# A change to a kernel

A Trainium2 kernel in Tile for eight cores. Each change is traced through the code before it is run; then its result is given, and at the end why.

## The inputs

From the reference program:

~~~python
D_MODEL = 2048
BATCH = 1
SEQ = 512
DEPTH = 1
CHUNK = 64
Q_BLOCK = 128
SSM_WIDTH = 1024
SSM_GROUP = 16
SSM_GROUPS = SSM_WIDTH // SSM_GROUP
SSM_STATE = 64
ATTN_WIDTH = 1024
N_HEADS = 8
HEAD_DIM = ATTN_WIDTH // N_HEADS // 2
V_DIM = 2 * HEAD_DIM
IN_WIDTH = SSM_WIDTH + 3 * ATTN_WIDTH + 2 * D_MODEL
_FF_RAW = -(-8 * D_MODEL // 3)
D_FF = -(-_FF_RAW // 256) * 256
N_BUCKETS = 32
MAX_DISTANCE = 128
RMS_EPS = 1e-6
SUBLN_EPS = 1e-5
kernel_name = "hybrid_s5_diffattn_gated_block"
~~~

## The kernel

This version passes the check below. Parts that the changes do not touch are left out, as marked.

~~~python
import math
import ml_dtypes
import numpy as np
import concourse.bass as bass
from concourse import mybir
AF = mybir.ActivationFunctionType
ALU = mybir.AluOpType
AX = mybir.AxisListType
BF = mybir.dt.bfloat16
F32 = mybir.dt.float32
FH = mybir.dt.float16
GROUPS = [list(range(8))]
ALL = ("core_a", "core_b", "hbm")
MAGIC = float(1.5 * 2**23)
TWO_PI = 6.2831845
LAMBDA_INIT = 0.2
def input_shard_spec():
    return {
# ... lines 19 to 31 left out
        "rel_bias": (None, ALL),
# ... lines 33 to 36 left out
def _bucket(rel):
# ... lines 38 to 42 left out
    return ret + min(15, 8 + int(math.floor(math.log(n / 8) / math.log(16) * 8 + 1e-9)))
def _consts():
# ... lines 45 to 50 left out
    oh = np.zeros((32, 640), np.float32)
    for r in range(639):
        oh[_bucket(r - 511), r] = 1.0
    return c.astype(ml_dtypes.bfloat16), oh.astype(ml_dtypes.bfloat16)
def kernel(tc, ins, outs):
    nc = tc.nc
    V, S, G, T, SP = nc.vector, nc.scalar, nc.gpsimd, nc.tensor, nc.sync
    cnp, ohnp = _consts()
    cst_d = nc.inline_tensor(cnp, name="cst_tab")
    oh_d = nc.inline_tensor(ohnp, name="oh_tab")
    bias_d = nc.dram_tensor("bias_row", [1, 640], BF)
    pid_sp = SP.partition_id()
    ET = mybir.EngineType
    with (
        tc.sbuf_pool(name="wts", bufs=1) as wp,
        tc.sbuf_pool(name="mid", bufs=1) as mp,
        tc.psum_pool(name="ps", bufs=1) as pp,
    ):
        def mm(name, shape=(128, 512), dt=F32):
            return pp.tile(list(shape), dt, name=name, tag="mm", bufs=3)
        def pair(name, shape=(128, 2, 512), dt=F32):
            return pp.tile(list(shape), dt, name=name, tag="pair", bufs=2)
        def tp(name, shape=(128, 1024), dt=BF):
            return pp.tile(list(shape), dt, name=name, tag="tp", bufs=1)
        def W(shape, name, dt=BF):
            return wp.tile(list(shape), dt, name=name)
        def M(shape, name, dt=BF):
# ... lines 78 to 80 left out
        Wf = [W([128, 4, 1408], f"Wf{q}") for q in range(4)]
        early_cm = tc.sbuf_pool(name="early", bufs=1)
        ep = early_cm.__enter__()
        def E(shape, name, dt=BF, **kw):
            return ep.tile(list(shape), dt, name=name, **kw)
        def E8(shape, name, dt=BF):
            return ep.tile(list(shape), dt, name=name, tag="b8k", bufs=3)
        def E4(shape, name, dt=BF):
            return ep.tile(list(shape), dt, name=name, tag="b4k", bufs=1)
        def E2(shape, name, dt=F32):
            return ep.tile(list(shape), dt, name=name, tag="b2k", bufs=10)
        def E1(shape, name, dt=F32):
            return ep.tile(list(shape), dt, name=name, tag="b1k", bufs=8)
        tgate = E([128, 4, 512], "tgate")
        start_cm = tc.manual_schedule(engines={ET.SP, ET.Pool, ET.DVE, ET.Activation, ET.PE})
        start_cm.__enter__()
        xs = [E8([128, 2, 2048], f"xs{n}") for n in range(2)]
        xs = [xs[n // 2][:, n % 2] for n in range(4)]
        xv = ins["x"][0].rearrange("(n p) d -> p n d", p=128)
# ... lines 100 to 110 stand in the diff
        jvec = cst[:, 384:389]
        flipb = cst[:, 392:520]
        lam2 = E([128, 2, 4], "lam2")
        lst = E([128, 4], "lst")
        bin_ = E([128, 2, 4, 16], "bin_")
# ... lines 116 to 131 stand in the diff
        qkw = E([128, 2], "qkw")
        sublw = E([128, 1], "sublw")
        w2 = W([128, 2], "w2")
        xo = E2([128, 4, 256], "xo", BF)
        win = ins["w_in"][0]
        Wu = E4([128, 16, 128], "Wu")
        Wqkv = E([128, 16, 384], "Wqkv")
        Wgt = [E([128, 16, 256], f"Wgt{g}") for g in range(2)]
        Wgl = W([128, 8, 128], "Wgl")
        Wpa = W([128, 8, 256], "Wpa")
        Wps = W([128, 8, 256], "Wps")
        Wo = W([128, 16, 256], "Wo")
        def wcols(c0, n):
            return win[:, bass.ds(pid_sp * n + c0, n)].rearrange("(k p) c -> p k c", p=128)
# ... lines 146 to 151 stand in the diff
            col(qkw[d * 64:d * 64 + 64, 0:1], "q_norm_w")
        SP.dma_start(out=Wqkv[:, :, 128:256], in_=wcols(2048, 128))
        for d in range(2):
            col(qkw[d * 64:d * 64 + 64, 1:2], "k_norm_w")
        SP.dma_start(out=Wqkv[:, :, 256:384], in_=wcols(3072, 128))
        SP.dma_start(out=Wgt[0][:], in_=wcols(4096, 256))
        for i, nm in enumerate(("lambda_q1", "lambda_k1", "lambda_q2", "lambda_k2")):
            SP.dma_start(out=lam4[:, i], in_=ins[nm][0].partition_broadcast(128))
        SP.dma_start(out=Wgt[1][:], in_=wcols(6144, 256))
        col(sublw[:], "subln_w")
        col(bglu[:], "b_glu")
        SP.dma_start(out=w2[:], in_=ins["norm2_w"][0][bass.ds(pid_sp * 256, 256)].rearrange("(m p) -> p m", p=128))
        SP.dma_start(out=xo[:], in_=ins["x"][0][:, bass.ds(pid_sp * 256, 256)].rearrange("(n p) c -> p n c", p=128))
        SP.dma_start(out=Wgl[:], in_=ins["w_glu"][0].rearrange("(k p) c -> p k c", p=128))
        SP.dma_start(out=Wpa[:], in_=ins["w_proj_attn"][0].rearrange("(k p) c -> p k c", p=128))
        SP.dma_start(out=Wps[:], in_=ins["w_proj_ssm"][0].rearrange("(k p) c -> p k c", p=128))
        SP.dma_start(out=Wo[:], in_=ins["w_out"][0].rearrange("(k p) c -> p k c", p=128))
        def after(d, mark):
            if mark is not None:
                tc.add_manual_dep(d.ins, mark.ins.name, mybir.DependencyInfo(mybir.DependencyClass.Sync, mybir.DependencyReason.DATA), reason="load behind the exchange")
        def wf_load(q, part, mark=None):
            src = [ins[nm][0].rearrange("(k p) c -> p k c", p=128)[:, q * 4:q * 4 + 4] for nm in ("w_ffn_gate", "w_ffn_up")]
            if part == 0:
                after(SP.dma_start(out=Wf[q][:, :, 0:704], in_=src[0]), mark)
            else:
                after(SP.dma_start(out=Wf[q][:, :, 704:768], in_=src[1][:, :, 640:704]), mark)
                after(SP.dma_start(out=Wf[q][:, :, 768:1408], in_=src[1][:, :, 0:640]), mark)
        for q in range(2):
            for part in range(2):
                wf_load(q, part)
        onesf = W([128, 128], "onesf", F32)
        nhalf = W([128, 20], "nhalf", F32)
        w1f = W([128, 16], "w1f", F32)
# ... lines 185 to 191 stand in the diff
            junk = E2([128, 1024], f"junk{n}", BF)
            junk2 = E2([128, 1024], f"junkv{n}", BF)
# ... lines 194 to 222 stand in the diff
        Bj = E2([128, 4, 2, 4, 2, 16], "Bj", BF)
        Cj = E2([128, 4, 2, 4, 2, 16], "Cj", BF)
        Ck = E([128, 2, 4, 2, 16], "Ck")
        rho = E2([128, 4, 128], "rho", F32)
# ... lines 227 to 261 stand in the diff
        G.tensor_tensor(xx, lr, dt_, ALU.mult)
        G.tensor_tensor(ph, li, dt_, ALU.mult)
# ... lines 264 to 270 stand in the diff
        G.tensor_tensor(jx[:], xx.unsqueeze(2).to_broadcast([128, 4, 5]), jv, ALU.mult)
        G.tensor_tensor(ang[:, 0], ph.unsqueeze(2).to_broadcast([128, 4, 5]), jv, ALU.mult)
        G.tensor_scalar(ang[:, 1], ang[:, 0], 0.25, None, ALU.add)
        angr = E([128, 2, 4, 5], "angr", F32)
        G.tensor_scalar(angr[:], ang[:], MAGIC, MAGIC, ALU.add, ALU.subtract)
        G.tensor_tensor(ang[:], ang[:], angr[:], ALU.subtract)
        nr, t0, t1, den, fr, fi = sm("nr"), sm("t0"), sm("t1"), sm("den"), sm("fr"), sm("fi")
        G.tensor_tensor(t0, lr, lr, ALU.mult)
# ... lines 279 to 287 stand in the diff
        sc = E([128, 2, 4, 5], "sc", F32)
        S.activation(sc[:], ang[:], AF.Sin, scale=TWO_PI)
# ... lines 290 to 313 stand in the diff
        G.tensor_tensor(ei[:], mag[:], sc[:, 0], ALU.mult)
        G.tensor_scalar(t0, mag[:, :, 1], 1.0, None, ALU.add)
        G.tensor_tensor(t0, t0, th, ALU.mult)
        G.tensor_tensor(t0, t0, sc[:, 1, :, 1], ALU.mult)
        G.tensor_tensor(t1, sh, sh, ALU.mult)
        G.tensor_scalar(t1, t1, -2.0, None, ALU.mult)
        G.tensor_tensor(nr, t1, t0, ALU.add)
# ... lines 321 to 323 left out
        G.tensor_tensor(t0, t0, t1, ALU.add)
        G.tensor_tensor(fr, t0, den, ALU.mult)
        t2, t3 = sm("t2"), sm("t3")
        G.tensor_tensor(t2, ni, lr, ALU.mult)
        G.tensor_tensor(t3, nr, li, ALU.mult)
        G.tensor_tensor(t2, t2, t3, ALU.subtract)
        G.tensor_tensor(fi, t2, den, ALU.mult)
        bbr = E([128, 4, 16], "bbr", F32)
        bbi = E([128, 4, 16], "bbi", F32)
        u0 = E([128, 4, 16], "u0", F32)
        u1 = E([128, 4, 16], "u1", F32)
        frb = fr.unsqueeze(2).to_broadcast([128, 4, 16])
        fib = fi.unsqueeze(2).to_broadcast([128, 4, 16])
        G.tensor_tensor(u0[:], bin_[:, 0], frb, ALU.mult)
        G.tensor_tensor(u1[:], bin_[:, 1], fib, ALU.mult)
        G.tensor_tensor(bbr[:], u0[:], u1[:], ALU.subtract)
        G.tensor_tensor(u0[:], bin_[:, 1], frb, ALU.mult)
        G.tensor_tensor(u1[:], bin_[:, 0], fib, ALU.mult)
        G.tensor_tensor(bbi[:], u0[:], u1[:], ALU.add)
        qq = {t: [E([128, 4, 4, 16], f"q{z}{t}", F32) for z in range(2)] for t in "bc"}
        def cmul(eng, dst, ar, ai, j0, neg, tag, ri):
            q0, q1 = qq[tag]
            def bc(e):
                return e[:, :, j0:j0 + 4].rearrange("p s j -> p j s").unsqueeze(3).to_broadcast([128, 4, 4, 16])
            def ab(a):
                return a.unsqueeze(1).to_broadcast([128, 4, 4, 16])
            if ri == 0:
                eng.tensor_tensor(q0[:], ab(ar), bc(er), ALU.mult)
                eng.tensor_tensor(q1[:], ab(ai), bc(ei), ALU.mult)
            else:
                eng.tensor_tensor(q0[:], ab(ar), bc(ei), ALU.mult)
                if neg:
                    eng.tensor_scalar(q0[:], q0[:], -1.0, None, ALU.mult)
                eng.tensor_tensor(q1[:], ab(ai), bc(er), ALU.mult)
            for gl in range(2):
                hp = slice(gl * 64, gl * 64 + 64)
                eng.tensor_tensor(dst[hp, :, ri, :, gl], q0[hp], q1[hp], ALU.subtract if (neg or ri == 0) else ALU.add)
        qT = E([128, 512], "qT", FH)
        kT = E([128, 512], "kT", FH)
        vt = E([128, 4, 128], "vt")
        oT = E([128, 512], "oT")
        pqs, rqs, qks = {}, {}, {}
        def qkv_mm(n, k0, k1, c0=0, c1=384):
# ... lines 367 to 382 stand in the diff
            qks[n] = qk
        def qkv_tr(n):
            pt = tp(f"pqk{n}", (128, 2, 128), FH)
            for i in range(2):
                T.transpose(pt[:, i], qks[n][:, 2 * i:2 * i + 2].rearrange("p g d -> p (g d)"), identh[:])
# ... lines 388 to 393 stand in the diff
            for m in range(2):
# ... lines 395 to 400 stand in the diff
            l2 = E([128, 2], f"l2{n}", F32)
            for m in range(2):
                S.activation(P[:, m, 0:N], ps[:, m, 0:N], AF.Exp, bias=mx[:, m:m + 1], accum_out=l2[:, m:m + 1])
            Ps[n], l2s[n] = P, l2
        def at_diff(n):
            N = 128 * (n + 1)
# ... lines 407 to 409 left out
            V.scalar_tensor_tensor(cc[:], l2s[n][:, 0:1], nlam, rl[:, 1:2], ALU.mult, ALU.mult)
            Pd = E1([128, 512], f"Pd{n}", BF)
            V.scalar_tensor_tensor(Pd[:, 0:N], Ps[n][:, 1, 0:N], cc[:], Ps[n][:, 0, 0:N], ALU.mult, ALU.add)
            rls[n], Pds[n] = rl, Pd
        PTs, pos = {}, {}
        def at_tr(n):
            pt = tp(f"ppt{n}", (128, 4, 128), BF)
            for b in range(n + 1):
                T.transpose(pt[:, b], Pds[n][:, b * 128:(b + 1) * 128], identb)
            PTs[n] = E1([128, 4, 128], f"PT{n}", BF)
            S.activation(PTs[n][:, 0:n + 1], pt[:, 0:n + 1], AF.Copy)
        def at_pv(n):
            po = mm(f"po{n}", (128, 128))
            for b in range(n + 1):
                T.matmul(po[:], PTs[n][:, b], vt[:, b], start=(b == 0), stop=(b == n))
            oj = E1([128, 128], f"oj{n}", F32)
            so = E([128, 1], f"so{n}", F32)
            S.activation(oj[:], po[:], AF.Square, scale=rls[n][:, 0:1], accum_out=so[:])
            G.tensor_scalar(so[:], so[:], 1.0 / 128, 1e-5, ALU.mult, ALU.add)
            G.tensor_tensor(so[:], so[:], nhalf[:, 0:1], ALU.pow)
            pos[n] = (po, so)
        def at_nrm(n):
            po, so = pos[n]
            on = E1([128, 128], f"on{n}", BF)
            V.tensor_scalar(on[:], po[:], rls[n][:, 0:1], so[:], ALU.mult, ALU.mult)
            ons[n] = on
        def at_out(n):
            pt2 = tp(f"pot{n}", (128, 128), BF)
            T.transpose(pt2[:], ons[n][:], identb)
            V.tensor_scalar(oT[:, n * 128:(n + 1) * 128], pt2[:], subw, None, ALU.mult)
            if n % 2 == 1:
                ah = slice(n * 128 - 128, n * 128 + 128)
                gather(c1, 1 + n // 2, attnG[:, :, ah], oT[:, ah])
        pgs = {}
        def gate(h, g, k0=0, k1=16):
            ts = slice(h * 256, h * 256 + 256)
            if k0 == 0:
# ... lines 447 to 455 stand in the diff
                wf_load(2 + z // 2, z % 2, t)
        def pxo(m):
            pt = mm(f"pxo{m}", (128, 4, 128), BF)
# ... lines 459 to 492 stand in the diff
        pb = tp("pb", (128, 4, 2, 128), BF)
        for j in range(4):
            for r in range(2):
                T.transpose(pb[:, j, r], Bj[:, j, r].rearrange("p s g c -> p (s g c)"), identb)
        S.activation(BT[:], pb[:], AF.Copy)
        Km = E([128, 4, 128], "Km")
        k0 = E2([128, 128], "k0")
        pk = mm("pk", (128, 4, 128), F32)
        for j in range(4):
            for st in range(4):
# ... lines 503 to 511 stand in the diff
        V.tensor_copy(dcf, dcol[:])
        V.scalar_tensor_tensor(Km[:, 0], identb, dcf, k0[:], ALU.mult, ALU.add)
        va = E8([128, 2, 2, 4, 128], "va", F32)
        vb = E8([128, 2, 4, 2, 128], "vb", F32)
        vv = va[:, 0]
        mts = (va[:, 1].rearrange("p a (b c) t -> p (a b) c t", b=2), vb[:, 0])
        pbus = [pair(f"pbu{pr}") for pr in range(2)]
        for pr in range(2):
            for s2 in range(2):
                st = pr * 2 + s2
                rows = slice(32 * st, 32 * st + 32)
# ... lines 523 to 530 stand in the diff
            m = [mts[pr][:, z] for z in range(4)]
            V.tensor_tensor(m[0], br, cs[:, ss], ALU.mult)
            V.tensor_tensor(m[1], bi, sn[:, ss], ALU.mult)
            V.tensor_tensor(m[2], bi, cs[:, ss], ALU.mult)
# ... lines 535 to 544 stand in the diff
        G.tensor_scalar(ident2[:], identb, 2.0, None, ALU.mult)
        lt = E([128, 64], "lt", F32)
        ld = sm("ld", 2)
# ... lines 548 to 566 stand in the diff
        py = mm("py", (128, 4, 128))
# ... lines 568 to 574 stand in the diff
        rr4 = E8([128, 4, 4, 128], "rr4")
        r0, r1, r2, r3 = (rr4[:, z] for z in range(4))
        V.tensor_tensor(r0, ww[:, 0], cs, ALU.mult)
        V.tensor_tensor(r1, ww[:, 1], sn, ALU.mult)
        V.tensor_tensor(SS[:, 0], r0, r1, ALU.subtract)
# ... lines 580 to 585 stand in the diff
            for i in range(4):
# ... lines 587 to 592 stand in the diff
        S.activation(g0[:], py[:], AF.Square)
# ... lines 594 to 600 stand in the diff
        ygG = E8([128, 8, 512], "ygG")
        coll1 = tc.collective(replica_groups=GROUPS, sems=7,
                              shared_outs=[yG[:], attnG[:], ygG[:], mG[0][:], mG[1][:]])
        c1 = coll1.__enter__()
# ... lines 605 to 619 stand in the diff
        at_pv(1)
        at_diff(2)
# ... lines 622 to 627 stand in the diff
        at_pv(2)
        at_diff(3)
        yg = E([128, 512], "yg")
        tg = E([128, 512], "tg")
        def glu(h):
            ts = slice(h * 256, h * 256 + 256)
            pgl = mm(f"pgl{h}", (128, 256))
            for k in range(8):
                T.matmul(pgl[:], Wgl[:, k], yG[:, k, ts], start=(k == 0), stop=(k == 7))
            S.activation(tg[:, ts], pgl[:], AF.Tanh, scale=0.25, bias=hb[:])
            V.scalar_tensor_tensor(yg[:, ts], tg[:, ts], 1.0, y2[:, ts], ALU.add, ALU.mult)
            gather(c1, 3 + h, ygG[:, :, ts], yg[:, ts])
        ams = {}
        def proj_attn(h):
            ts = slice(h * 256, h * 256 + 256)
            ams[h] = [E1([128, 256], f"am{h}{m}", BF) for m in range(2)]
            for m in range(2):
                pa = mm(f"pa{h}{m}", (128, 256))
                for k in range(8):
                    T.matmul(pa[:], Wpa[:, k, m * 128:(m + 1) * 128], attnG[:, k, ts], start=(k == 0), stop=(k == 7))
                V.scalar_tensor_tensor(ams[h][m][:], tgate[:, 2 + m, ts], 1.0, pa[:], ALU.add, ALU.mult)
        def proj_ssm(h):
            ts = slice(h * 256, h * 256 + 256)
            mo = E1([128, 2, 256], f"mo{h}", BF)
            for m in range(2):
                pz = mm(f"pz{h}{m}", (128, 256))
                for k in range(8):
                    T.matmul(pz[:], Wps[:, k, m * 128:(m + 1) * 128], ygG[:, k, ts], start=(k == 0), stop=(k == 7))
                bm = E1([128, 256], f"bm{h}{m}", F32)
                V.scalar_tensor_tensor(bm[:], tgate[:, m, ts], 1.0, pz[:], ALU.add, ALU.mult)
                V.scalar_tensor_tensor(mo[:, m], bm[:], 0.25, ams[h][m][:], ALU.mult, ALU.add)
            gather(c1, 5 + h, mG[h][:].rearrange("p r m f -> p r (m f)"), mo[:].rearrange("p m f -> p (m f)"))
        glu(0)
        at_nrm(2)
        at_tr(3)
        glu(1)
        at_out(2)
        at_pv(3)
# ... lines 666 to 681 left out
        def L(shape, name, dt=BF, **kw):
# ... lines 683 to 697 left out
        def wout(h, m):
            ts = slice(h * 256, h * 256 + 256)
            pw = mm(f"pw{h}{m}", (128, 256))
            for k in range(16):
                T.matmul(pw[:], Wo[:, k, m * 128:(m + 1) * 128], mG[h][:, k // 2, k % 2], start=(k == 0), stop=(k == 15))
            xf = L([128, 256], f"xf{m}", F32)
            V.scalar_tensor_tensor(xf[:], pw[:], 0.5, x_ownT[:, m, ts], ALU.mult, ALU.add)
            V.tensor_scalar(pays[h][:, m * 256:(m + 1) * 256], xf[:], w2f[:, m:m + 1], None, ALU.mult)
            sqx[h, m] = L([128, 256], f"sqx{h}{m}", F32)
# ... lines 707 to 713 stand in the diff
            st = L([128, 4], f"st{h}")
            V.tensor_copy(st[:, 0:2], pst[:])
            V.tensor_tensor(st[:, 2:4], pst[:], st[:, 0:2], ALU.subtract)
            gather(c2, 2 + h, stG[h][:], st[:])
        dgb = {}
        def stat_use(h):
            sr = L([128, 2], f"sr{h}", F32)
            V.tensor_reduce(sr[:], stG[h][:].rearrange("p r (z i) -> p i z r", z=2), AX.XY, ALU.add)
            V.tensor_scalar(sr[:], sr[:], 1.0 / 2048, 1e-6, ALU.mult, ALU.add)
            G.tensor_tensor(sr[:], sr[:], nhalf[:, 0:2], ALU.pow)
            for i in range(2):
# ... lines 725 to 731 stand in the diff
            S.activation(rb2[h][:], prr[:], AF.Copy)
        wout(0, 0)
        wout(0, 1)
        gather(c2, 0, x2G[0][:], pays[0][:])
        wout(1, 0)
        stat_send(0)
        wout(1, 1)
        gather(c2, 1, x2G[1][:], pays[1][:])
        dsrc = ins["w_ffn_down"][0].rearrange("(r f) c -> r f c", r=8)
        def wd_load(r, mark):
            after(SP.dma_start(out=Wd[:, r], in_=dsrc[r, 0:640].rearrange("(j p) c -> p j c", p=128)), mark)
            after(SP.dma_start(out=WdH[r * 16:(r + 1) * 16], in_=dsrc[r, 640:704].rearrange("(a b) c -> b a c", a=4)), mark)
        inc = [0, 0]
        for h in range(2):
            ts = slice(h * 256, h * 256 + 256)
            for j in range(6):
                pf = mm(f"pf{h}{j}", (128, 2, 256))
# ... lines 749 to 751 left out
                us = L([128, 256], f"us{j % 2}", BF)
                tt = L([128, 256], f"tt{j % 2}", BF)
                hh = L([128, 256], f"hh{j % 2}", BF)
                if j < 5:
                    for z in range(2):
                        for k in range(16):
                            T.matmul(pf[:, z], Wf[k // 4][:, k % 4, z * 768 + j * 128:z * 768 + (j + 1) * 128],
# ... lines 759 to 761 left out
                else:
                    for k in range(16):
                        T.matmul(pf[:, 0], Wf[k // 4][:, k % 4, 640:768],
# ... lines 765 to 778 left out
                S.activation(tt[pz], gs[pz], AF.Tanh, scale=0.5)
                V.tensor_tensor(us[pz], up, ru, ALU.mult)
                V.scalar_tensor_tensor(hh[pz], tt[pz], 1.0, gs[pz], ALU.add, ALU.mult)
                V.tensor_tensor(hid[pz], hh[pz], us[pz], ALU.mult)
                if j < 5:
                    inc[h] += c2.remote_dma_broadcast_einops(hG[:, :, j, ts], hid[:], remote_sem=c2.sems[4 + h], repeat="R p f -> S p R f")
                else:
                    inc[h] += c2.remote_dma_broadcast_einops(hH[:, :, ts], hid[0:64], remote_sem=c2.sems[4 + h],
                                                             repeat="R (a b) f -> S (R b) a f", sizes={"a": 4, "b": 16})
            c2.wait_inc(c2.sems[4 + h], inc[h], acquire=[hG[:, :, :, ts], hH[:, :, ts]])
        si = 6
        for n in range(4):
            tn = slice(n * 128, n * 128 + 128)
            ob = L([128, 256], f"ob{n}")
            for c0, c1_ in ((0, 256),) if n < 3 else ((0, 128), (128, 256)):
                pd = mm(f"pd{n}{c0}", (128, 256))
                po = pd[:, 0:c1_ - c0]
                if c1_ - c0 == 256:
                    for m in range(2):
                        T.matmul(pd[:, m * 128:(m + 1) * 128], x2T[:, m, tn], ident2[:], start=(m == 0), stop=False, skip_group_check=True)
                else:
                    T.matmul(po, x2T[:, c0 // 128, tn], ident2[:], start=True, stop=False, skip_group_check=True)
                for j in range(5):
                    for r in range(8):
                        T.matmul(po, hG[:, r, j, tn], Wd[:, r, j, c0:c1_], start=False, stop=False, skip_group_check=True)
# ... lines 804 to 812 left out
~~~

## The check

Each version is built for the chip and then run in the instruction-level simulator with its race detector on. The run must end, and the outputs must be finite and agree with the reference within bounds. A version can fail by a data race, a semaphore race, a deadlock, NaN or inf, wrong values, a read of memory that it has not written, or a refusal by the build. The simulator fills memory that was never written with NaN and refuses most reads of bytes that still belong to an earlier tile. Tile gives a tile its slot at its first write; tiles of one tag take their slots in the order in which the code first writes them, while other ready work may be reordered; a deadlock over slots is found when the kernel is built.

## Change 1, to the kernel above

~~~diff
--- before.py
+++ after.py
@@ -100,11 +100,9 @@
         cst = W([128, 520], "cst")
         w1r = E([16, 128], "w1r")
         SP.dma_start(out=xs[0], in_=xv[:, 0])
+        S.dma_start(out=cst[:], in_=cst_d[:, :])
+        S.dma_start(out=w1r[:], in_=ins["norm1_w"][0].rearrange("(k p) -> k p", p=128))
         SP.dma_start(out=xs[1], in_=xv[:, 1])
-        SP.dma_start(out=cst[:], in_=cst_d[:, :])
-        SP.dma_start(out=w1r[:], in_=ins["norm1_w"][0].rearrange("(k p) -> k p", p=128))
-        SP.dma_start(out=xs[2], in_=xv[:, 2])
-        SP.dma_start(out=xs[3], in_=xv[:, 3])
         identb = cst[:, 0:128]
         kvec = cst[:, 128:256]
         mask32 = cst[:, 256:384]
@@ -116,16 +114,17 @@
         cin = E([128, 2, 2, 64], "cin")
         oh = E2([32, 640], "oh", BF)
         relb = E([32, 1], "relb")
+        for gl in range(2):
+            S.dma_start(out=lst[gl * 64:gl * 64 + 64], in_=ins["log_step"][0].rearrange("(st gl) -> gl st", gl=2)[gl].partition_broadcast(64))
         for i, nm in enumerate(("lam_re", "lam_im")):
             G.dma_start(out=lam2[:, i], in_=ins[nm][0].rearrange("(st gl) s -> (gl s) st", gl=2))
-        for gl in range(2):
-            G.dma_start(out=lst[gl * 64:gl * 64 + 64], in_=ins["log_step"][0].rearrange("(st gl) -> gl st", gl=2)[gl].partition_broadcast(64))
-        G.dma_start(out=relb[:], in_=ins["rel_bias"][:, :])
-        G.dma_start(out=oh[:], in_=oh_d[:, :])
         def bc_load(i):
             G.dma_start(out=bin_[:, i], in_=ins[("ssm_b_re", "ssm_b_im")[i]][0].rearrange("(st gl) s c -> (gl s) st c", gl=2))
             G.dma_start(out=cin[:, i, 0], in_=ins[("ssm_c_re", "ssm_c_im")[i]][0].rearrange("g c s -> (g c) s"))
         bc_load(0)
+        bc_load(1)
+        G.dma_start(out=relb[:], in_=ins["rel_bias"][:, :])
+        G.dma_start(out=oh[:], in_=oh_d[:, :])
         dcol = E([128, 1], "dcol")
         bglu = W([128, 1], "bglu")
         lam4 = E([128, 4, 64], "lam4")
@@ -146,6 +145,8 @@
         def col(t, nm):
             SP.dma_start(out=t, in_=ins[nm][0].rearrange("(p o) -> p o", o=1))
         SP.dma_start(out=Wu[:], in_=wcols(0, 128))
+        SP.dma_start(out=xs[2], in_=xv[:, 2])
+        SP.dma_start(out=xs[3], in_=xv[:, 3])
         col(dcol[:], "ssm_d")
         SP.dma_start(out=Wqkv[:, :, 0:128], in_=wcols(1024, 128))
         for d in range(2):
@@ -185,7 +186,8 @@
         V.memset(onesf[:], 1.0)
         V.memset(nhalf[:, 0:16], -0.5)
         V.memset(nhalf[:, 16:20], -1.0)
-        xT = E([128, 16, 512], "xT", FH)
+        xTh = [E([128, 16, 256], f"xT{h}", (BF, FH)[h]) for h in range(2)]
+        rb0 = E([128, 256], "rb0", F32)
         rstd1 = E([128, 4], "rstd1", F32)
         ss1 = E([128, 8], "ss1", F32)
         def squares(n):
@@ -194,29 +196,52 @@
             S.activation(junk[:], xs[n][:, 0:1024], AF.Square, accum_out=ss1[:, n:n + 1])
             V.tensor_tensor_reduce(junk2[:], xs[n][:, 1024:2048], xs[n][:, 1024:2048], 1.0, 0.0, ALU.mult, ALU.add,
                                    accum_out=ss1[:, 4 + n:5 + n])
+        mss = {}
         def stat(n):
-            ms = E([128, 1], f"ms{n}", F32)
-            V.tensor_tensor(ms[:], ss1[:, n:n + 1], ss1[:, 4 + n:5 + n], ALU.add)
-            V.tensor_scalar(ms[:], ms[:], 1.0 / 2048, 1e-6, ALU.mult, ALU.add)
-            G.tensor_tensor(rstd1[:, n:n + 1], ms[:], nhalf[:, 0:1], ALU.pow)
+            mss[n] = E([128, 1], f"ms{n}", F32)
+            V.tensor_scalar(mss[n][:], ss1[:, n:n + 1], ss1[:, 4 + n:5 + n], 2048.0 * 1e-6, ALU.add, ALU.add)
+            G.tensor_tensor(rstd1[:, n:n + 1], mss[n][:], nhalf[:, 0:1], ALU.pow)
         dgs = {}
         def diag(n):
-            dgs[n] = E([128, 128], f"dgx{n}")
+            dgs[n] = E1([128, 128], f"dgx{n}", BF if n >= 2 else F32)
             V.tensor_scalar(dgs[n][:], identb, rstd1[:, n:n + 1], None, ALU.mult)
-        def xpose(h, kgs):
-            for kg in kgs:
-                pt = (pair if kg in (2, 4, 7) else mm)(f"xt{h}{kg}", (128, 2, 256))[:]
-                for kk in range(2):
-                    k = kg * 2 + kk
-                    for i in range(2):
-                        T.matmul(pt[:, kk, i * 128:(i + 1) * 128], xs[2 * h + i][:, k * 128:(k + 1) * 128], dgs[2 * h + i][:], start=True, stop=True)
-                if kg % 2 == 0:
-                    for kk in range(2):
-                        k = kg * 2 + kk
-                        S.activation(xT[:, k, h * 256:(h + 1) * 256], pt[:, kk], AF.Copy, scale=w1f[:, k:k + 1])
-                else:
-                    V.tensor_tensor(xT[:, kg * 2:kg * 2 + 2, h * 256:(h + 1) * 256], pt,
-                                    w1f[:, kg * 2:kg * 2 + 2].unsqueeze(2).to_broadcast([128, 2, 256]), ALU.mult)
+        def evac(eng, h, k, n, src):
+            if eng is S:
+                for z in range(n):
+                    S.activation(xTh[h][:, k + z], src[:, z], AF.Copy, scale=w1f[:, k + z:k + z + 1])
+            else:
+                V.tensor_tensor(xTh[h][:, k:k + n], src, w1f[:, k:k + n].unsqueeze(2).to_broadcast([128, n, 256]), ALU.mult)
+        def xpose_raw():
+            pts = [(mm if kg < 3 else pair)(f"xr{kg}", (128, 4, 256), BF) for kg in range(4)]
+            for i in range(2):
+                for k in range(16):
+                    T.transpose(pts[k // 4][:, k % 4, i * 128:(i + 1) * 128], xs[i][:, k * 128:(k + 1) * 128], identb)
+            for kg in range(4):
+                evac(S, 0, kg * 4, 2, pts[kg][:, 0:2])
+                evac(V, 0, kg * 4 + 2, 2, pts[kg][:, 2:4])
+        def xpose_norm():
+            spans = {"A": (0, 4), "B": (4, 4), "C": (8, 2), "D": (10, 2), "E": (12, 2), "F": (14, 2)}
+            pts = {}
+            def mms(g, i):
+                k0, n = spans[g]
+                if g not in pts:
+                    pts[g] = (pair if n == 4 else mm)(f"xt{g}", (128, n, 256))
+                for z in range(n):
+                    T.matmul(pts[g][:, z, i * 128:(i + 1) * 128], xs[2 + i][:, (k0 + z) * 128:(k0 + z + 1) * 128], dgs[2 + i][:], start=True, stop=True)
+            def out(g, eng):
+                evac(eng, 1, spans[g][0], spans[g][1], pts[g][:])
+            for g in "CDEAB":
+                mms(g, 0)
+            for g in "CDEAB":
+                mms(g, 1)
+            out("C", V)
+            out("D", S)
+            mms("F", 0)
+            mms("F", 1)
+            out("E", V)
+            out("A", S)
+            out("B", V)
+            out("F", S)
         identh = W([128, 128], "identh", FH)
         ident2 = W([128, 128], "ident2")
         Hb = E([128, 512], "Hb")
@@ -227,35 +252,22 @@
         pu = tp("pu", (128, 512), F32)
         def u_half(h):
             for k in range(16):
-                T.matmul(pu[:, h * 256:(h + 1) * 256], Wu[:, k], xT[:, k, h * 256:(h + 1) * 256], start=(k == 0), stop=(k == 15))
+                T.matmul(pu[:, h * 256:(h + 1) * 256], Wu[:, k], xTh[h][:, k], start=(k == 0), stop=(k == 15))
         f = {}
         def sm(name, cols=4):
             f[name] = E([128, cols], "s_" + name, F32)
             return f[name][:]
+        dt_ = sm("dt")
+        pw1 = pair("pw1", (128, 16), BF)
+        T.transpose(pw1[:], w1r[:], identb[0:16, 0:16])
         squares(0)
-        stat(0)
-        squares(1)
-        prb = pair("prb")
-        T.matmul(prb[0:1, 0, :], relb[:], oh[:, 0:512], start=True, stop=True)
-        T.matmul(prb[0:1, 1, 0:128], relb[:], oh[:, 512:640], start=True, stop=True)
-        brow = E2([1, 640], "brow", BF)
-        S.activation(brow[:], prb[0:1].rearrange("p a b -> p (a b)")[:, 0:640], AF.Copy)
-        pw1 = mm("pw1", (128, 16), BF)
-        T.transpose(pw1[:], w1r[:], identb[0:16, 0:16])
-        diag(0)
-        stat(1)
-        V.tensor_copy(w1f[:], pw1[:])
-        G.dma_start(out=bias_d[:, :], in_=brow[:])
-        bc_load(1)
-        diag(1)
-        squares(2)
-        stat(2)
+        V.tensor_scalar(w1f[:], pw1[:], math.sqrt(2048.0), None, ALU.mult)
+        S.activation(dt_, lst[:], AF.Exp)
         G.memset(Hb[64:128, 448:512], -1e30)
-        dt_ = sm("dt")
-        S.activation(dt_, lst[:], AF.Exp)
-        xpose(0, range(0, 4))
-        squares(3)
-        diag(2)
+        G.tensor_copy(identh[:], identb)
+        G.memset(Bj[:], 0.0)
+        G.memset(Ck[:], 0.0)
+        G.memset(Cj[:], 0.0)
         lr, li, xx, ph, rr = sm("lr"), sm("li"), sm("xx"), sm("ph"), sm("rr")
         G.tensor_scalar(lr, lam2[:, 0], -1e-4, None, ALU.min)
         G.tensor_copy(li, lam2[:, 1])
@@ -264,7 +276,6 @@
         G.tensor_scalar(ph, ph, 1.0 / (2 * math.pi), None, ALU.mult)
         G.tensor_scalar(rr, ph, MAGIC, MAGIC, ALU.add, ALU.subtract)
         G.tensor_tensor(ph, ph, rr, ALU.subtract)
-        stat(3)
         jx = E([128, 4, 5], "jx", F32)
         ang = E([128, 2, 4, 5], "ang", F32)
         jv = jvec.unsqueeze(1).to_broadcast([128, 4, 5])
@@ -279,9 +290,13 @@
         G.tensor_tensor(t1, li, li, ALU.mult)
         G.tensor_tensor(den, t0, t1, ALU.add)
         G.tensor_tensor(den, den, nhalf[:, 16:20], ALU.pow)
-        diag(3)
         mag = E([128, 4, 5], "mag", F32)
-        xpose(0, range(4, 8))
+        xpose_raw()
+        squares(1)
+        stat(0)
+        stat(1)
+        diag(0)
+        diag(1)
         S.activation(mag[:], jx[:], AF.Exp)
         th = sm("th")
         S.activation(th, xx, AF.Tanh, scale=0.5)
@@ -290,24 +305,28 @@
         sh = sm("sh")
         S.activation(sh, ph, AF.Sin, scale=TWO_PI / 2)
         u_half(0)
-        xpose(1, range(0, 8))
-        u_half(1)
+        prb = pair("prb")
+        T.matmul(prb[0:1, 0, :], relb[:], oh[:, 0:512], start=True, stop=True)
+        T.matmul(prb[0:1, 1, 0:128], relb[:], oh[:, 512:640], start=True, stop=True)
+        brow = E2([1, 640], "brow", BF)
+        S.activation(brow[:], prb[0:1].rearrange("p a b -> p (a b)")[:, 0:640], AF.Copy)
+        prx = mm("prx", (128, 256))
+        for i in range(2):
+            T.matmul(prx[:, i * 128:(i + 1) * 128], onesf[:], dgs[i][:], start=True, stop=True)
+        S.activation(rb0[:], prx[:], AF.Copy)
+        V.tensor_copy(cin[:, :, 1], cin[:, :, 0])
+        squares(2)
+        stat(2)
+        squares(3)
+        stat(3)
+        G.dma_start(out=bias_d[:, :], in_=brow[:])
+        diag(2)
+        ctf = E([128, 2, 4, 16], "ctf", F32)
+        diag(3)
+        xpose_norm()
         uT = E([128, 4, 128], "uT")
-        G.tensor_copy(identh[:], identb)
-        G.memset(Bj[:], 0.0)
-        G.memset(Ck[:], 0.0)
-        V.tensor_copy(cin[:, :, 1], cin[:, :, 0])
-        tang2 = E8([128, 2, 2, 4, 128], "tang2", F32)
-        tang, tangr = tang2[:, 0], tang2[:, 1]
-        for st in range(4):
-            V.tensor_scalar(tang[:, 0, st], kvec, ph[:, st:st + 1], None, ALU.mult)
-            V.tensor_scalar(tang[:, 1, st], kvec, ph[:, st:st + 1], 0.25, ALU.mult, ALU.add)
-        V.tensor_scalar(tangr, tang, MAGIC, MAGIC, ALU.add, ALU.subtract)
-        V.tensor_tensor(tang, tang, tangr, ALU.subtract)
-        S.activation(uT[:], pu[:].rearrange("p (k i) -> p i k", i=4), AF.Copy)
-        rot = E2([128, 2, 4, 128], "rot", BF)
-        S.activation(rot[:], tang, AF.Sin, scale=TWO_PI)
-        sn, cs = rot[:, 0], rot[:, 1]
+        def uview(ap):
+            return ap.rearrange("p (k i) -> p i k", i=4)
         er = E([128, 4, 5], "er", F32)
         ei = E([128, 4, 5], "ei", F32)
         G.tensor_tensor(er[:], mag[:], sc[:, 1], ALU.mult)
@@ -367,16 +386,19 @@
             if n not in pqs:
                 pqs[n] = mm(f"pq{n}", (128, 384))
             for k in range(k0, k1):
-                T.matmul(pqs[n][:, c0:c1], xT[:, k, n * 128:(n + 1) * 128], Wqkv[:, k, c0:c1], start=(k == 0), stop=(k == 15))
+                T.matmul(pqs[n][:, c0:c1], xTh[n // 2][:, k, (n % 2) * 128:(n % 2) * 128 + 128], Wqkv[:, k, c0:c1], start=(k == 0), stop=(k == 15))
         def qkv_stat(n):
             sq = E1([128, 4, 64], f"sq{n}", F32)
             S.activation(sq[:].rearrange("p g d -> p (g d)"), pqs[n][:, 0:256], AF.Square)
-            S.activation(vt[:, n], pqs[n][:, 256:384], AF.Copy)
             s4 = E([128, 4], f"s4{n}", F32)
             V.tensor_reduce(s4[:], sq[:], AX.X, ALU.add)
-            V.tensor_scalar(s4[:], s4[:], 1.0 / 64, 1e-6, ALU.mult, ALU.add)
+            eps = 1e-6 if n >= 2 else mse[:, n:n + 1]
+            V.tensor_scalar(s4[:], s4[:], 1.0 / 64, eps, ALU.mult, ALU.add)
             rqs[n] = E([128, 4], f"rq{n}", F32)
             G.tensor_tensor(rqs[n][:], s4[:], nhalf[:, 0:4], ALU.pow)
+        mse = E([128, 2], "mse", F32)
+        def v_out(n):
+            S.activation(vt[:, n], pqs[n][:, 256:384], AF.Copy, scale=rstd1[:, n:n + 1] if n < 2 else 1.0)
         def qkv_norm(n):
             qk = E1([128, 4, 64], f"qk{n}", FH)
             V.tensor_tensor(qk[:], pqs[n][:, 0:256].rearrange("p (g d) -> p g d", g=4), rqs[n][:].unsqueeze(2).to_broadcast([128, 4, 64]), ALU.mult)
@@ -388,6 +410,7 @@
             S.activation(qT[:, n * 128:(n + 1) * 128], pt[:, 0], AF.Copy)
             S.activation(kT[:, n * 128:(n + 1) * 128], pt[:, 1], AF.Copy, scale=kscale)
         Ps, l2s, rls, Pds, ons = {}, {}, {}, {}, {}
+        scs = {}
         def at_scores(n):
             N = 128 * (n + 1)
             ps = pair(f"ps{n}")
@@ -395,6 +418,10 @@
                 hp = slice(64 * m, 64 * m + 64)
                 T.matmul(ps[:, m, 0:N], flipb, Hb[:, 512 - N:512], start=True, stop=False)
                 T.matmul(ps[:, m, 0:N], qT[hp, n * 128:(n + 1) * 128], kT[hp, 0:N], start=False, stop=True)
+            scs[n] = ps
+        def at_max(n):
+            N = 128 * (n + 1)
+            ps = scs[n]
             mx = E([128, 2], f"mx{n}", F32)
             V.tensor_reduce(mx[:], ps[:, :, 0:N], AX.X, ALU.max, negate=True)
             P = E2([128, 2, 512], f"P{n}", BF)
@@ -447,9 +474,11 @@
                 pgs[h, g] = mm(f"pg{h}{g}", (128, 256))
             pg = pgs[h, g]
             for k in range(k0, k1):
-                T.matmul(pg[:], Wgt[g // 2][:, k, (g % 2) * 128:(g % 2) * 128 + 128], xT[:, k, ts], start=(k == 0), stop=(k == 15))
+                T.matmul(pg[:], Wgt[g // 2][:, k, (g % 2) * 128:(g % 2) * 128 + 128], xTh[h][:, k], start=(k == 0), stop=(k == 15))
             if k1 < 16:
                 return
+            if h == 0:
+                V.tensor_tensor(pg[:], pg[:], rb0[:], ALU.mult)
             t = S.activation(tgate[:, g, ts], pg[:], AF.Tanh, scale=0.5)
             if 3 <= h * 4 + g <= 6:
                 z = h * 4 + g - 3
@@ -459,34 +488,61 @@
             for n in range(4):
                 T.transpose(pt[:, n], xo[:, n, m * 128:(m + 1) * 128], identb)
             S.activation(x_ownT[:, m], pt[:].rearrange("p n t -> p (n t)"), AF.Copy)
+        for n in range(2):
+            V.tensor_scalar(mse[:, n:n + 1], mss[n][:], 1e-6, None, ALU.mult)
+        qkv_mm(0, 0, 16, 0, 128)
+        qkv_mm(1, 0, 16, 0, 128)
+        u_half(1)
+        pc = pair("pc", (128, 2, 128), BF)
+        for i in range(2):
+            T.transpose(pc[:, i], cin[:, i].rearrange("p d s -> p (d s)"), identb)
+        V.tensor_tensor(uT[:, :, 0:64], uview(pu[:, 0:256]), uview(rb0[:]), ALU.mult)
+        S.activation(uT[:, :, 64:128], uview(pu[:, 256:512]), AF.Copy)
+        tang2 = E8([128, 2, 2, 4, 128], "tang2", F32)
+        tang, tangr = tang2[:, 0], tang2[:, 1]
+        for st in range(4):
+            V.tensor_scalar(tang[:, 0, st], kvec, ph[:, st:st + 1], None, ALU.mult)
+            V.tensor_scalar(tang[:, 1, st], kvec, ph[:, st:st + 1], 0.25, ALU.mult, ALU.add)
+        V.tensor_scalar(tangr, tang, MAGIC, MAGIC, ALU.add, ALU.subtract)
+        V.tensor_tensor(tang, tang, tangr, ALU.subtract)
+        rot = E2([128, 2, 4, 128], "rot", BF)
+        S.activation(rot[:], tang, AF.Sin, scale=TWO_PI)
+        sn, cs = rot[:, 0], rot[:, 1]
         kscale = sm("kscale", 1)
         V.tensor_tensor(kscale, qkw[:, 0:1], qkw[:, 1:2], ALU.mult)
         V.tensor_scalar(kscale, kscale, 0.125, None, ALU.mult)
-        V.memset(Cj[:], 0.0)
-        pc = mm("pc", (128, 2, 128), BF)
-        for i in range(2):
-            T.transpose(pc[:, i], cin[:, i].rearrange("p d s -> p (d s)"), identb)
-        ctf = E([128, 2, 4, 16], "ctf", F32)
         for gl in range(2):
             hp = slice(gl * 64, gl * 64 + 64)
             pcv = pc[hp].rearrange("p i (st gl c) -> p i st gl c", gl=2, c=16)
             V.tensor_copy(ctf[hp], pcv[:, :, :, gl])
             V.tensor_copy(Ck[hp, 0, :, gl], ctf[hp, 0])
             V.tensor_scalar(Ck[hp, 1, :, gl], ctf[hp, 1], -1.0, None, ALU.mult)
-        qkv_mm(0, 0, 16, 0, 256)
-        qkv_mm(0, 0, 16, 256, 384)
+        cmul(G, Bj, bbr[:], bbi[:], 0, False, "b", 0)
+        G.dma_start(out=Hb[0:64], in_=bass.AP(bias_d, 0, [[1, 64], [1, 512]]))
+        G.dma_start(out=Hb[64:128, 0:448], in_=bass.AP(bias_d, 64, [[1, 64], [1, 448]]))
+        cmul(V, Bj, bbr[:], bbi[:], 0, False, "c", 1)
+        qkv_mm(2, 0, 16, 0, 128)
+        qkv_mm(0, 0, 16, 128, 256)
         qkv_stat(0)
-        cmul(G, Bj, bbr[:], bbi[:], 0, False, "b", 0)
-        cmul(V, Bj, bbr[:], bbi[:], 0, False, "c", 1)
-        qkv_mm(1, 0, 16)
+        qkv_mm(1, 0, 16, 128, 256)
         qkv_norm(0)
-        qkv_mm(2, 0, 8)
-        qkv_tr(0)
-        qkv_mm(2, 8, 16)
         qkv_stat(1)
         cmul(V, Cj, ctf[:, 0], ctf[:, 1], 1, True, "c", 0)
-        G.dma_start(out=Hb[0:64], in_=bass.AP(bias_d, 0, [[1, 64], [1, 512]]))
-        G.dma_start(out=Hb[64:128, 0:448], in_=bass.AP(bias_d, 64, [[1, 64], [1, 448]]))
+        qkv_mm(2, 0, 16, 128, 256)
+        qkv_norm(1)
+        qkv_stat(2)
+        cmul(G, Cj, ctf[:, 0], ctf[:, 1], 1, True, "b", 1)
+        qkv_mm(0, 0, 16, 256, 384)
+        qkv_tr(0)
+        v_out(0)
+        qkv_mm(1, 0, 16, 256, 384)
+        qkv_tr(1)
+        v_out(1)
+        qkv_mm(2, 0, 16, 256, 384)
+        qkv_norm(2)
+        v_out(2)
+        qkv_mm(3, 0, 16, 0, 256)
+        qkv_stat(3)
         G.tensor_copy(rho[:], mag[:, :, 4:5].to_broadcast([128, 4, 128]))
         G.memset(rho[:, :, 0:1], 0.0)
         BT = E2([128, 4, 2, 128], "BT", BF)
@@ -503,9 +559,8 @@
                 for r in range(2):
                     T.matmul(pk[:, j, st * 32:(st + 1) * 32], Bj[:, j, r].rearrange("p s g c -> p (s g c)"),
                              Ck[:, r, st].rearrange("p g c -> p (g c)"), start=(r == 0), stop=(r == 1))
-        qkv_norm(1)
-        qkv_mm(3, 0, 8)
-        qkv_tr(1)
+        qkv_mm(3, 0, 16, 256, 384)
+        v_out(3)
         V.tensor_tensor(k0[:], pk[:, 0], mask32, ALU.mult)
         V.tensor_tensor(Km[:, 1:4], pk[:, 1:4], mask32.unsqueeze(1).to_broadcast([128, 3, 128]), ALU.mult)
         dcf = sm("dcf", 1)
@@ -523,8 +578,6 @@
                 for r in range(2):
                     for i in range(4):
                         T.matmul(pbus[pr][:, s2, r * 128:(r + 1) * 128], BT[rows, 3 - i, r], uT[rows, i], start=(i == 0), stop=(i == 3))
-        qkv_stat(2)
-        cmul(V, Cj, ctf[:, 0], ctf[:, 1], 1, True, "c", 1)
         def mults(pr):
             ss = slice(pr * 2, pr * 2 + 2)
             br, bi = pbus[pr][:, :, 0:128], pbus[pr][:, :, 128:256]
@@ -535,10 +588,8 @@
             V.tensor_tensor(m[3], br, sn[:, ss], ALU.mult)
             V.tensor_tensor(vv[:, 0, ss], m[0], m[1], ALU.add)
             G.tensor_tensor(vv[:, 1, ss], m[2], m[3], ALU.subtract)
+        qkv_norm(3)
         mults(0)
-        qkv_norm(2)
-        qkv_mm(3, 8, 16)
-        qkv_stat(3)
         mults(1)
         gate(0, 0)
         qkv_tr(2)
@@ -548,19 +599,11 @@
         V.tensor_tensor_reduce(lt[:], lam4[:, 0], lam4[:, 1], 1.0, 0.0, ALU.mult, ALU.add, accum_out=ld[:, 0:1])
         V.tensor_tensor_reduce(lt[:], lam4[:, 2], lam4[:, 3], 1.0, 0.0, ALU.mult, ALU.add, accum_out=ld[:, 1:2])
         S.activation(ld, ld, AF.Exp)
-        nlam = sm("nlam", 1)
-        V.tensor_tensor(nlam, ld[:, 1:2], ld[:, 0:1], ALU.subtract)
-        V.tensor_scalar(nlam, nlam, LAMBDA_INIT, None, ALU.subtract)
-        subw = sm("subw", 1)
-        V.tensor_scalar(subw, sublw[:], 1.0 - LAMBDA_INIT, None, ALU.mult)
-        w2f = W([128, 2], "w2f", F32)
-        V.tensor_copy(w2f[:], w2[:])
-        hb = E([128, 1], "hb", F32)
-        V.tensor_scalar(hb[:], bglu[:], 0.5, None, ALU.mult)
         ww = E2([128, 2, 4, 128], "ww", BF)
         V.tensor_tensor_scan(ww[:, 0].rearrange("p s k -> p (s k)"), rho[:].rearrange("p s k -> p (s k)"),
                              vv[:, 0].rearrange("p s k -> p (s k)"), 0.0, ALU.mult, ALU.add)
         at_scores(0)
+        at_max(0)
         V.tensor_tensor_scan(ww[:, 1].rearrange("p s k -> p (s k)"), rho[:].rearrange("p s k -> p (s k)"),
                              vv[:, 1].rearrange("p s k -> p (s k)"), 0.0, ALU.mult, ALU.add)
         gate(0, 1, 0, 8)
@@ -568,7 +611,6 @@
         for j in range(4):
             T.matmul(py[:, j:4].rearrange("p i k -> p (i k)"), Km[:, j], uT[:, 0:4 - j].rearrange("p i k -> p (i k)"),
                      start=(j == 0), stop=False, skip_group_check=True)
-        qkv_norm(3)
         gate(0, 1, 8, 16)
         qkv_tr(3)
         SS = E2([128, 2, 4, 128], "SS", BF)
@@ -580,6 +622,15 @@
         V.tensor_tensor(r2, ww[:, 0], sn, ALU.mult)
         V.tensor_tensor(r3, ww[:, 1], cs, ALU.mult)
         V.tensor_tensor(SS[:, 1], r2, r3, ALU.add)
+        nlam = sm("nlam", 1)
+        V.tensor_tensor(nlam, ld[:, 1:2], ld[:, 0:1], ALU.subtract)
+        V.tensor_scalar(nlam, nlam, LAMBDA_INIT, None, ALU.subtract)
+        subw = sm("subw", 1)
+        V.tensor_scalar(subw, sublw[:], 1.0 - LAMBDA_INIT, None, ALU.mult)
+        w2f = W([128, 2], "w2f", F32)
+        V.tensor_copy(w2f[:], w2[:])
+        hb = E([128, 1], "hb", F32)
+        V.tensor_scalar(hb[:], bglu[:], 0.5, None, ALU.mult)
         at_diff(0)
         gate(0, 2)
         for st in range(4):
@@ -587,6 +638,7 @@
                 for r in range(2):
                     T.matmul(py[st * 32:(st + 1) * 32, i, 1:128], Cj[:, i, r, st].rearrange("p g c -> p (g c)"),
                              SS[:, r, st, 0:127], start=False, stop=(r == 1 and i == 3), skip_group_check=True)
+        at_tr(0)
         y2 = E([128, 512], "y2")
         g0 = E2([128, 4, 128], "g0", F32)
         g1 = E2([128, 4, 128], "g1", F32)
@@ -594,7 +646,6 @@
         V.tensor_scalar(g0[:], g0[:], 0.044715, 1.0, ALU.mult, ALU.add)
         V.tensor_tensor(g1[:], g0[:], py[:], ALU.mult)
         S.activation(g1[:], g1[:], AF.Tanh, scale=math.sqrt(2.0 / math.pi))
-        at_scores(1)
         gate(0, 3, 0, 8)
         yG = E8([128, 8, 512], "yG")
         attnG = E8([128, 8, 512], "attnG")
@@ -605,15 +656,17 @@
         def gather(c, i, dst, src, pat="R p f -> S p R f", acq=None, sizes=None):
             inc = c.remote_dma_broadcast_einops(dst, src, remote_sem=c.sems[i], repeat=pat, sizes=sizes)
             c.wait_inc(c.sems[i], inc, acquire=[acq if acq is not None else dst])
-        at_tr(0)
+        at_scores(1)
+        at_max(1)
+        at_pv(0)
         gate(0, 3, 8, 16)
         V.scalar_tensor_tensor(y2[:].rearrange("p (k i) -> p i k", i=4), g1[:], 1.0, py[:], ALU.add, ALU.mult)
         gather(c1, 0, yG[:], y2[:])
-        at_pv(0)
         at_diff(1)
         at_scores(2)
         gate(1, 0, 0, 8)
         at_nrm(0)
+        at_max(2)
         at_tr(1)
         gate(1, 0, 8, 16)
         at_out(0)
@@ -622,6 +675,7 @@
         at_scores(3)
         gate(1, 1, 0, 8)
         at_nrm(1)
+        at_max(3)
         at_tr(2)
         gate(1, 1, 8, 16)
         at_out(1)
@@ -707,7 +761,7 @@
             S.activation(sqx[h, m][:], xf[:], AF.Square)
             V.tensor_copy(x2T[:, m, ts], xf[:])
         def stat_send(h):
-            pst = tp(f"pst{h}", (128, 2), F32)
+            pst = pair(f"pst{h}", (128, 2), F32)
             for i in range(2):
                 for m in range(2):
                     T.matmul(pst[:, i:i + 1], sqx[h, m][:, i * 128:(i + 1) * 128], onesf[:, 0:1], start=(m == 0), stop=(m == 1))
@@ -725,7 +779,7 @@
                 dgb[h, i] = L([128, 128], f"dgb{i}", F32)
                 V.tensor_scalar(dgb[h, i][:], identb, sr[:, i:i + 1], None, ALU.mult)
         def stat_row(h):
-            prr = tp(f"prr{h}", (128, 256), F32)
+            prr = pair(f"prr{h}", (128, 256), F32)
             for i in range(2):
                 dg = dgb[h, i]
                 T.matmul(prr[:, i * 128:(i + 1) * 128], onesf[:], dg[:], start=True, stop=True)
~~~

### Trace

1. Hunks in diff order.
 - Loads: cst, w1r and lst move to the S queue; xs[2], xs[3] go behind Wu on SP; bc_load(1) precedes relb and oh.
 - xT (FH, 512 tokens) becomes xTh[0] (BF) and xTh[1] (FH), 256 tokens each; rb0 and mss appear.
 - rstd1 is now (ss + 2048e-6)^-0.5; w1f carries sqrt(2048).
 - dgx moves to tag b1k; xpose splits into xpose_raw and xpose_norm.
 - pw1 and pc move from mm to pair; prb, brow, identh and the Bj, Cj, Ck memsets move.
 - qkv_mm runs in column pieces; v_out and mse are new; gate multiplies by rb0 for h == 0.
 - at_scores splits off at_max; one Cj cmul moves from V to G.
 - nlam, subw, w2f, hb move later; at_tr(0) and at_pv(0) move earlier, at_scores(1) later.
 - pst and prr move from tp to pair.

2. Is the loading legal? xs, Wu and lam4 already arrive over SP into BF tiles without a cast. Lst on S would need log_step to be BF too. The Trainium skill (DMA page) ties a cast to GpSimd, so a float32 log_step would be refused. The spec lines are mostly left out; the one visible entry, `(None, ALL)`, names no dtype, and SP reads many inputs into BF tiles. A separate dtype for log_step is not shown. The partition_broadcast form is also used for lam4 on SP, and a strided last dim for w2. No fault shows.

3. Is the norm algebra right? Let ms = ss + 2048e-6, so rstd1 = ms^-0.5. True rstd = (ss/2048 + 1e-6)^-0.5 = sqrt(2048)·rstd1. w1f = w1·sqrt(2048), so half 1 gives x·rstd1·w1·sqrt(2048), which is correct. Half 0 holds x·w1·sqrt(2048) and lacks rstd1 per token. Each consumer of xTh[0] must add it:
 - u: `V.tensor_tensor(uT[:, :, 0:64], uview(pu[:, 0:256]), uview(rb0[:]), ALU.mult)`. uview of 256 tokens is [128, 4, 64]; k = t // 4 runs 0 to 63, matching columns 0:64. Half 1 fills 64:128.
 - gate: for h == 0, `pg` times rb0 after k1 == 16, before Tanh. Partial calls return earlier, so the product occurs once.
 - v: scale is rstd1[:, n] for n < 2; tokens lie on partitions there.
 - q, k: normalised q has mean(raw²)/ms + 1e-6, which equals (mean(raw²) + 1e-6·ms)/ms; mse = 1e-6·ms is that eps. The factor cancels in raw·rq.
 No consumer is missed among the printed lines.

4. Does rb0 hold rstd1 by token? dgx0 and dgx1 are F32 diagonals; ones.T @ diag gives prx[p, j] = rstd1_j. Copied by S to F32. Its first reads, uT and gate(0,0), come later. Magnitudes are harmless: raw values are about 45 times larger, in BF or fp32. BF in place of FH for half 0 costs 2 bits or so of mantissa, as in the other BF operands.

5. Are names and bytes ready? w1f is written after squares(0), before xpose_raw. `stat(0)` follows squares(0), diag follows stat. mss is filled before mse; mse is filled before qkv_stat(0). kscale is set before qkv_tr(0). ctf is declared before use and filled from pc before the Cj cmul. cin's copies come after both bc_loads. nlam precedes at_diff(0); subw precedes at_out(0); hb precedes glu. Cj is cleared on G before either cmul writes it.

6. Tag mm, 3 slots, taken in written order, engines in order.
 - xr0, xr1, xr2; prx takes a slot after evac of xr0. C, D take the next two; E needs prx, read by the rb0 copy written earlier. F needs C, whose `out("C", V)` precedes `mms("F", 0)`.
 - pq0, pq1, pq2 take D, E, F slots, all drained in lines before. pq3 needs pq0: qkv_norm(0) and v_out(0) are earlier. pk needs pq1: v_out(1) is earlier.
 - pg00, then pg01 (half) and py, pg02, pg03 (half). Suspicion: at_pv(0) now comes before gate(0,3,8,16) and before y2 reads py. Live then: py, pg03, po0, exactly three, with pg02 freed by its Tanh. No cycle: pg03 finishes, y2 frees py, then pg10 starts.

7. Tag pair, 2 slots: pw1, xr3, prb (after the w1f read), A (after xr3 evac), B (after brow), pc, pbu0, pbu1, ps0 to ps3. pbu1 needs pc drained: the ctf reads precede. ps2 needs ps0, read by at_max(0); ps3 needs ps1, read by at_max(1), which comes before at_scores(3). Later pst and prr find ps drained in the printed code.

8. Tag tp, 1 slot: pu lives from u_half(0) to the uT writes. pc left mm for pair, and the first other tp tile is pqk0 in qkv_tr(0), after uT. ppt0 follows pqk3, which S drained. That closes it.

9. SBUF tags. b8k: two xs, tang2, va (xs drained), vb, rr4, then yG, attnG, ygG as each frees. b2k, 10 slots: at squares(1) live or taken are oh, xo, junk0, junkv0, Bj, Cj, junk1, junkv1, at most eight; junk tiles free at once, and oh after prb. Later xo, Bj, Cj, rot, rho, BT, k0 make seven. b1k, 8 slots: dgx0 to dgx3, then sq and qk; at most qk0 to qk2 plus an sq stand before qkv_tr(0).

10. Space: xTh equals xT (16 KiB); rb0 adds 1024 bytes and the four BF dgx of 256 bytes leave the plain tiles. Net growth is mse, a padded 32 bytes.

11. PSUM bits and collisions. qkv_mm(0) over 0:128, later 128:256 with start=True clears bits of the whole bank (the Trainium skill, PSUM page), not data; the first group is complete, so its sums stay. The same holds for u_half(0) and u_half(1) in pu's bank. The raw transposes accumulate nothing: unit step, 128 two-byte elements, even and aligned. S and V both read xr banks and pu; Tile serialises two engines within one bank. Gate's in-place product has one PSUM input and writes fp32, which is legal.

12. G operands: the moved cmul reads ctf, er, ei and writes Cj, all SBUF; evacuations of PSUM stay on S and V. q0, q1 of tag "b" are reused on G after the Bj cmul, and Tile orders the reuse.

13. bias_d: brow is written before the G store; both Hb loads come later in the code, and Tile tracks the DRAM tensor's write and reads. Hb's memset covers 64:128, 448:512, apart from the loads.

14. Weighing: no fault followed to the end. The riskiest access is xTh[0] read without rstd1, closed by the rb0, mse and v_out lines of step 3; next is po0 as third mm slot, closed in step 6. What remains is log_step's unseen dtype and the unknown bound against BF rounding. The forecast is a pass.

Verdict before the run: it passes the check (chance of passing: 87 in 100).

### Result

The version passed the check.

## Why change 1 passed

A near version deadlocked:

~~~text
concourse.bass_interp.DeadlockException: Deadlock detected!
Tile xtE_376 (needed by I-377, InstMatmult from kernel.py::230) is waiting for a slot of tag 'mm' of pool 'ps' (bufs=3); all of that tag's slots are held by pc_347, xtC_370, xtD_373.
If the tiles on a line above must be live at the same time, raise bufs= for their tag or give some of them another tag.
Core 0, ins I-378, InstMatmult from kernel.py::230 deadlocked waiting for instruction I-377, InstMatmult from kernel.py::230 to start in instruction I-378
Core 0, ins I-380, InstMatmult from kernel.py::230 deadlocked waiting for instruction I-378, InstMatmult from kernel.py::230 to start in instruction I-380
[cut]
~~~

From that version to this one:

~~~diff
--- before.py
+++ after.py
@@ -316,7 +316,4 @@
         S.activation(rb0[:], prx[:], AF.Copy)
         V.tensor_copy(cin[:, :, 1], cin[:, :, 0])
-        pc = mm("pc", (128, 2, 128), BF)
-        for i in range(2):
-            T.transpose(pc[:, i], cin[:, i].rearrange("p d s -> p (d s)"), identb)
         squares(2)
         stat(2)
@@ -497,4 +494,7 @@
         qkv_mm(1, 0, 16, 0, 128)
         u_half(1)
+        pc = pair("pc", (128, 2, 128), BF)
+        for i in range(2):
+            T.transpose(pc[:, i], cin[:, i].rearrange("p d s -> p (d s)"), identb)
         V.tensor_tensor(uT[:, :, 0:64], uview(pu[:, 0:256]), uview(rb0[:]), ALU.mult)
         S.activation(uT[:, :, 64:128], uview(pu[:, 256:512]), AF.Copy)
~~~

The tightest place is the three `mm` slots in `xpose_norm`. `for g in "CDEAB": mms(g, 0)` first-writes xtC, xtD and xtE before any evacuation. `out("C", V)` needs the `mms("C", 1)` half, which is written after `mms("E", 0)`. So a slot must already be free, or freed by earlier work, when xtE starts.

In the passing version the preceding `mm` tile is prx. Its only reader, `S.activation(rb0[:], prx[:], AF.Copy)`, is written earlier, so xtE gets prx's slot. Then pc, now `pair("pc", ...)`, takes the slot of xtA or xtB, which `out("A", S)` and `out("B", V)`, both written earlier, drain.

The near version put `pc = mm(...)` between prx and `xpose_norm`. Its readers, the `ctf` writes, stand far below, on V behind `out("C", V)`, and `start_cm` holds DVE in written order. The message shows the result: xtE waits while slots are "held by pc_347, xtC_370, xtD_373". Matmul I-378 then waits for I-377 to start, and I-380 for I-378. xtC and xtD cannot be finished and drained, because their remaining matmuls are queued behind xtE's; pc's readers wait on V behind xtC's drain.

The deciding rule is that a tile needs a free slot at its first write, with PE held in written order; the message shows both. The near version gave no program for a chip.

The trace in hindsight. Step 6 decided it: "E needs prx, read by the rb0 copy written earlier"; step 7 closed pc in `pair`. Step 14 then ranked other accesses first.

Step 4 is false: "costs 2 bits or so of mantissa"; fp16 has 10 fraction bits and bf16 7, so 3. Step 9 overcounts, though its bound holds: "at most qk0 to qk2 plus an sq stand before qkv_tr(0)"; `qkv_norm(2)` is written after `qkv_tr(0)`, so of the qk tiles only qk0 and qk1 stand there. Both verdicts hold.

Step 2 rested on log_step's unseen dtype, and step 4 on an unseen error bound. The pass settles both for this check: the build took the load and the values agreed.

To carry over. When a change moves a PSUM tile between tags or earlier in the code, list the tag's slot holders at each later first write, and check that a slot is free or that at least one holder's last reader does not depend on matmuls queued behind that write.
